# A change to a kernel

A Trainium2 kernel in Tile. Each change is traced through the code before it is run; then its result is given, and at the end why.

## The inputs

From the reference program:

~~~python
D_MODEL = 1024
BATCH = 1
SEQ = 128
DEPTH = 1
DEC_BATCH = 1
DEC_SEQ = 2048
PAST_LEN = 256
GRID_W = 64
D_MIX = D_MODEL
D_REC = D_MIX // 2
D_POOL = D_MIX - D_REC
REC_HEADS = 4
REC_DK = D_REC // REC_HEADS
REC_DV = D_REC // REC_HEADS
CHUNK = 32
POOL_WINDOWS = (2, 4, 8, 16)
POOL_GROUPS = len(POOL_WINDOWS)
POOL_GW = D_POOL // POOL_GROUPS
D_IN = 5 * D_REC + D_POOL
D_FF = -(-8 * D_MODEL // (3 * 256)) * 256
DEEPNORM_ALPHA = (2.0 * DEPTH) ** 0.25
DEEPNORM_BETA = (8.0 * DEPTH) ** -0.25
LN_EPS = 1e-5
RMS_EPS = 1e-6
kernel_name = "hymba_hgrn2_pool_dit_step"
_first_inputs = setup_inputs
_narrow_inputs = setup_inputs
~~~

The reference program's inputs, by name, type and shape:

~~~text
x_prompt: float32 [1, 128, 1024]
x_sample: float32 [1, 2048, 1024]
state_hgrn_fwd: float32 [1, 1, 4, 128, 128]
state_hgrn_bwd: float32 [1, 1, 4, 128, 128]
c: float32 [1, 1024]
c_ctx: float32 [1024]
w_mod: float32 [1, 1024, 6144]
b_mod: float32 [1, 6144]
w_in: float32 [1, 1024, 3072]
lb_fwd_raw: float32 [2, 512]
lb_bwd_raw: float32 [2, 512]
hgrn_norm_g: float32 [1, 128]
pool_w: float32 [1, 4, 128, 128]
pool_scale: float32 [1, 512]
w_out: float32 [1, 1024, 1024]
ln1_g: float32 [1, 1024]
ln1_b: float32 [1, 1024]
w_ffn_gate: float32 [1, 1024, 2816]
w_ffn_up: float32 [1, 1024, 2816]
w_ffn_down: float32 [1, 2816, 1024]
ln2_g: float32 [1, 1024]
ln2_b: float32 [1, 1024]
~~~

## The kernel

This version passes the check below. Parts that the changes do not touch are left out, as marked.

~~~python
from contextlib import ExitStack
import concourse.bass as bass
import concourse.tile as tile
from concourse import mybir
from concourse._compat import with_exitstack
F32 = mybir.dt.float32
F32R = mybir.dt.float32r
I32 = mybir.dt.int32
AF = mybir.ActivationFunctionType
ALU = mybir.AluOpType
PSUM = bass.MemoryType.PSUM
DRAM = bass.MemoryType.DRAM
P = 128
D = 1024
KT = 8
NS = 16
NT = 17
T = NT * P
H = 4
DFF = 2816
NF = DFF // P
ALPHA = 2.0 ** 0.25
LN_EPS = 1e-5
RMS_EPS = 1e-6
POOLW = (2, 4, 8, 16)
GR, GC = 32, 64
WINS = [(0, 3), (3, 3), (6, 3), (9, 3), (12, 3), (15, 2)]
NW = 3 * P
LAG = 1
DP = 400
FK = 4
WB = 6
RB3 = 6
LA = 5
EP = 2
EW = 3
XP = 400
PADD = (1, 1, 1, 1)
PLO = (0, 0, 0, 0, 0, 0, 0)
# ... lines 40 to 43 left out
VB = 6
XB = 1
YB = 2
VG = ((0, 1), (2,))
TL = 6
UQ = lambda nc: nc.scalar
UB = 6
PL = 2
PS = 20
MS = 0
MP = 0
WOP = False
YLP = True
NOWV = 2
EC = (1, 1, 1, 1, 1, 3)
TT = (0, 1, 1, 1, 1, 0)
PO = (0, 0)
HB = 9
RB = {"zk": 6, "sq": 5}
OWIN = [(0, 3), (3, 3), (6, 3), (9, 3), (12, 3), (15, 2)]
SBS = [(0, 384), (768, 384), (1536, 320)]
NP = NF // 2
PCS = [[[(0, b + h * n, n)] for h in range(2)] for b, n in SBS[:2]]
PCS.append([[(0, 1536 + 256 * h, 256), (256, NS * P + 64 * h, 64)] for h in range(2)])
DWIN = [(0, 4), (4, 4), (8, 4), (12, 3), (15, 2)]
def f(ap):
    return ap.bitcast(F32)
@with_exitstack
def body(ctx: ExitStack, tc: tile.TileContext, xT, x, wmT, bmT, cc, w_in, w_v, w_u, lbf, lbb, ng, pw, ps,
# ... lines 73 to 75 left out
    V, A, G, PE, SY = nc.vector, nc.scalar, nc.gpsimd, nc.tensor, nc.sync
    dram = ctx.enter_context(tc.tile_pool(name="dram", bufs=1, space=DRAM))
    sq_d = dram.tile([H, P, T], F32, name="sq_d")
    v_d = dram.tile([T, H * P], F32, name="v_d")
    ob_d = dram.tile([H, P, NT, P], F32, name="ob_d")
    u_d = dram.tile([H, P, T], F32, name="u_d")
    y_d = [dram.tile([KT, P, n * P], F32, name=f"y_d{w}") for w, (_, n) in enumerate(WINS)]
    h2_d = [[dram.tile([KT, P, n], F32, name=f"h2_d{i}{h}") for h in range(2)] for i, (_, n) in enumerate(SBS)]
    t_d = [[dram.tile([4, P, n], F32, name=f"t_d{i}{q}") for q in range(4)] for i, (_, n) in enumerate(SBS)]
    x1_d = dram.tile([T, D], F32, name="x1_d")
    act_d = dram.tile([NF, P, T], F32, name="act_d")
    cp = ctx.enter_context(tc.tile_pool(name="const", bufs=1))
    ident = cp.tile([P, P], F32, name="ident")
    ones = cp.tile([P, P], F32, name="ones")
    V.memset(ones, 1.0)
    mhalf = cp.tile([P, 4], F32, name="mhalf")
    V.memset(mhalf, -0.5)
    mod = cp.tile([P, 2, 48], F32, name="mod")
    bm = cp.tile([P, 48], F32, name="bm")
    def split(hi, lo, src, pool=False, after=None):
        c_ = A.activation(hi, src, AF.Copy)
        if after is not None:
            order(c_, after)
        if pool:
            G.tensor_tensor(lo, src, f(hi), op=ALU.subtract)
        else:
            V.tensor_tensor(lo, src, f(hi), op=ALU.subtract)
    def mm3(out, w, m, start, stop):
        PE.matmul(out, w[0], m[0], start=start, stop=False)
        PE.matmul(out, w[0], m[1], start=False, stop=False)
        PE.matmul(out, w[1], m[0], start=False, stop=stop)
    def gate_row(o_, dgp, pps, i, j0, nm):
        for hh in range(2):
            ps_ = pps(f"gbp{nm}{hh}")
            for j in range(4):
                dg = dgp.tile([P, P], F32, tag="dg", name=f"dg{nm}{hh}{j}", bufs=1)
                c_ = j0 + 4 * hh + j
                V.tensor_scalar(dg, ident, mod[:, i, c_:c_ + 1], None, op0=ALU.mult)
                PE.matmul(ps_[:, j * P:j * P + P], ones, dg, start=True, stop=True)
            A.activation(o_[:, hh * 512:hh * 512 + 512], ps_, AF.Copy)
    R = "tile"
    keep = tc.keep_in_program_order
    def order(later, earlier):
        tc.add_manual_dep(later.ins, earlier.ins.name,
                          mybir.DependencyInfo(mybir.DependencyClass.NoSync, mybir.DependencyReason.DATA),
                          reason="function table order")
    sg = ExitStack()
    wst = sg.enter_context(tc.tile_pool(name="wst", bufs=2, reuse_waits=R))
    sa = ExitStack()
    sw = ExitStack()
    wA = sw.enter_context(tc.tile_pool(name="wA", bufs=16, reuse_waits=R))
    with ExitStack() as sx:
        hp = sx.enter_context(tc.tile_pool(name="hp", bufs=HB, reuse_waits=R))
        xp = sx.enter_context(tc.tile_pool(name="xp", bufs=3, reuse_waits=R))
        sB = ExitStack()
        cbp = sB.enter_context(tc.tile_pool(name="cbp", bufs=1, side="right", reuse_waits=R))
        cbt = [cbp.tile([P, D], F32, name=f"cb{i}") for i in range(2)]
        def cond(i):
            SY.dma_start(cbt[i], cc[i:i + 1, :].broadcast_to([P, D]))
            A.activation(cbt[i], cbt[i], AF.Silu)
        cond(0)
        def modcol(wt, j, i, jk=None):
            if jk is None:
                jk = cbp.tile([P, D], mybir.dt.bfloat16, tag="jkg", name=f"jk{j}_{i}")
            return V.scalar_tensor_tensor(out=jk, in0=wt, scalar=1.0, in1=cbt[i], op0=ALU.mult, op1=ALU.mult,
                                          accum_out=mod[:, i, j:j + 1])
        def modcol_p(wt, j, i):
            G.tensor_tensor(wt, wt, cbt[i], op=ALU.mult)
        def modacc(wt, j):
            return A.activation(wt, wt, AF.Copy, accum_out=mod[:, 1, j:j + 1])
        def modfin(eng, i, j, n, add):
            m_ = mod[:, i, j:j + n]
            eng.tensor_tensor(m_, m_, bm[:, j:j + n], op=ALU.add)
            if add:
                eng.tensor_scalar(m_, m_, add, None, op0=ALU.add)
        def hcalc(hi, lo, xs, k, ci):
            sc = mod[:, ci, 8 + k:9 + k]
            sh = mod[:, ci, k:k + 1]
            A.activation(hi, xs, AF.Identity, scale=sc, bias=sh)
            V.tensor_scalar(xs, xs, sc, sh, op0=ALU.mult, op1=ALU.add)
            hl[0] = V.tensor_tensor(lo, xs, f(hi), op=ALU.subtract)
# ... lines 157 to 159 left out
        def hwin(w, sw):
            t0, n = WINS[w]
            N = n * P
            hs = []
            for k in range(KT):
                xs = xp.tile([P, NW], F32, tag="xs", name=f"xs{sw}_{w}_{k}")
                hlast[0] = SY.dma_start(xs[:, :N], xT[k, :, t0 * P:t0 * P + N])
                hi = hp.tile([P, NW], F32R, tag="hhi", name=f"hhi{sw}_{w}_{k}")
                lo = hp.tile([P, NW], F32R, tag="hlo", name=f"hlo{sw}_{w}_{k}")
# ... lines 169 to 173 left out
        def load_m(m, after=None):
            st = wst.tile([P, KT, P], F32, tag="wst", name=f"st{m}")
            SY.dma_start(st, w_in[m])
            hi = wA.tile([P, KT, P], F32R, tag="wA", name=f"wmh{m}")
            lo = wA.tile([P, KT, P], F32R, tag="wA", name=f"wml{m}")
            split(hi, lo, st, after=after)
            return hi, lo
        with ExitStack() as s0:
            up = s0.enter_context(tc.tile_pool(name="up", bufs=1, reuse_waits=R))
            uh = s0.enter_context(tc.tile_pool(name="uh", bufs=2, reuse_waits=R))
            uacc = s0.enter_context(tc.tile_pool(name="uacc", bufs=8, space=PSUM, reuse_waits=R))
            wu, wmt = [], {}
            def uscale(us, ps_, m, c0, N):
                L = min(N, NS * P - c0)
                i_ = A.activation(us[:, :L], ps_[:, :L], AF.Copy, scale=1.0 / POOLW[m] ** 2)
                if L < N:
                    i_ = A.activation(us[:, L:N], ps_[:, L:N], AF.Copy, scale=1.0 / POOLW[m])
                return i_
            su = ExitStack()
            usp = su.enter_context(tc.tile_pool(name="usp", bufs=4, side="right", reuse_waits=R))
            for bi, segs in enumerate((((0, 512), (512, 512)), ((1024, 512), (1536, 384)))):
                W = sum(n for _, n in segs)
                pss = {}
                for m in range(H):
                    for si, (c0, N) in enumerate(segs):
                        pss[m, si] = uacc.tile([P, 512], F32, tag="ua", name=f"ua{bi}_{m}_{si}")[:, :N]
                for k in range(KT):
                    hi = uh.tile([P, D], F32R, tag="uhi", name=f"uhi{bi}_{k}")[:, :W]
                    lo = uh.tile([P, D], F32R, tag="ulo", name=f"ulo{bi}_{k}")[:, :W]
                    if bi == 0:
                        for j, add in ((k, 0.0), (8 + k, 1.0)):
                            wt = wA.tile([P, D], F32, tag="wA", name=f"wm{j}")
# ... lines 206 to 212 left out
                    if bi == 0:
                        st = wst.tile([P, H * P], F32, tag="wst", name=f"stu{k}")
                        SY.dma_start(st, w_u[k])
                        wuh = up.tile([P, H * P], F32R, name=f"wuh{k}")
                        wul = up.tile([P, H * P], F32R, name=f"wul{k}")
# ... lines 218 to 220 left out
                    xs = uh.tile([P, D], F32, tag="uxs", name=f"uxs{bi}_{k}", bufs=2)[:, :W]
# ... lines 222 to 243 left out
                if bi == 0:
                    us = [usp.tile([P, D], F32, tag="us", name=f"us{bi}_{m}") for m in range(H)]
                    su.close()
                    wB = sB.enter_context(tc.tile_pool(name="wB", bufs=1, side="right", reuse_waits=R))
                else:
                    us = [uh.tile([P, D], F32R if m > 1 else F32, tag=t_, name=f"us{bi}_{m}", bufs=2)[:, :W]
# ... lines 250 to 258 left out
            for k in range(KT):
                st = wst.tile([P, H * P], F32, tag="wst", name=f"stv{k}")
                SY.dma_start(st, w_v[k])
                hi = wB.tile([P, H * P], F32R, name=f"wvh{k}")
                lo = wB.tile([P, H * P], F32R, name=f"wvl{k}")
# ... lines 264 to 267 left out
            uw = [uacc.tile([P, 512], F32, tag="ua", name=f"ua2_{m}") for m in range(2 * H)][H:]
            for m in range(H):
# ... lines 270 to 274 left out
                us = uh.tile([P, 2 * P], F32, tag="us", name=f"us2_{m}")
# ... lines 276 to 281 left out
        for nm, src in (("lbf", lbf), ("lbb", lbb)):
            r = cp.tile([P, 2, H], F32, name=f"{nm}r")
            SY.dma_start(r, src)
            mx = cp.tile([P, H], F32, name=f"{nm}m")
# ... lines 286 to 291 left out
            lb_ = cp.tile([P, H], F32, name=f"{nm}t")
            V.tensor_tensor(lb_, r[:, 0], mx, op=ALU.mult)
            om_ = cp.tile([P, H], F32, name=f"{nm}o")
            V.tensor_scalar(om_, lb_, -1.0, 1.0, op0=ALU.mult, op1=ALU.add)
            nm_ = cp.tile([P, H], F32, name=f"{nm}n")
            V.tensor_scalar(nm_, om_, -1.0, None, op0=ALU.mult)
            small[nm] = (lb_, om_, nm_)
        ngt = cp.tile([P, 1], F32, name="ngt")
        SY.dma_start(ngt, ng)
        SY.dma_start(ident, ident_in)
        acc = sa.enter_context(tc.tile_pool(name="acc", bufs=3, space=PSUM, reuse_waits=R))
        rps = sx.enter_context(tc.tile_pool(name="rps", bufs=1, space=PSUM, reuse_waits=R))
        rp = sx.enter_context(tc.tile_pool(name="rp", bufs=2, reuse_waits=R))
        sft = [rp.tile([P, 3, P], F32, name=f"sf{i}", bufs=1) for i in range(2)]
        seg = rp.tile([P, P], F32, name="seg", bufs=1)
        V.memset(seg, 1.0)
        V.memset(seg[:, ::32], 0.0)
        xbanks = [rps.tile([P, 3, P], F32, name=f"xbank{i}") for i in range(2)]
# ... lines 310 to 312 left out
        mask = rp.tile([P, 3, P], I32, tag="mask", name="mkb", bufs=1)
        SY.dma_start(mask, mkb)
        def gemm_fm(wm_, hs, N, nm):
            ps_ = acc.tile([P, NW], F32, tag="acc", name=f"a{nm}")
            for k in range(KT):
                hi, lo = hs[k]
                mm3(ps_[:, :N], (wm_[0][:, k], wm_[1][:, k]), (hi[:, :N], lo[:, :N]), k == 0, k == KT - 1)
            return ps_[:, :N]
        def gemm_pair(wms, hs, N, nms):
            ps_ = [acc.tile([P, NW], F32, tag="acc", name=f"a{nm}")[:, :N] for nm in nms]
            for k in range(KT):
                hi, lo = hs[k]
                for wm_, p_ in zip(wms, ps_):
                    mm3(p_, (wm_[0][:, k], wm_[1][:, k]), (hi[:, :N], lo[:, :N]), k == 0, k == KT - 1)
            return ps_
        sfi = [0]
        lastexp = [None]
        def rt(tag, nm, N=NW, **kw):
            return rp.tile([P, NW], F32, tag=tag, name=f"{tag}{nm}", **kw)[:, :N]
        def batch(zs, rs, N, cs, u):
            lb_, om_, nm_ = cs
            tab = []
# ... lines 335 to 352 left out
        def rec(hd, w, k_, b_, sq, vt, fwd, u):
            t0, n = WINS[w]
            N = n * P
# ... lines 356 to 360 left out
            L = b4[:, :, :, e]
            pt = rp.tile([P, 3, 11], F32, tag="pt", name=f"pt{u}")[:, :n]
# ... lines 363 to 388 left out
            qs = rp.tile([P, 3, 2, 32], F32, tag="q64", name=f"q64{u}")[:, :n]
            ks = rp.tile([P, 3, 2, 32], F32, tag="k64", name=f"k64{u}")[:, :n]
# ... lines 391 to 398 left out
            def bc(a, j):
                return a.unsqueeze(3).to_broadcast([P, n, j, 32])
            E = G if fwd and PO[1] else V
# ... lines 402 to 406 left out
        def rec_pe(args, S):
# ... lines 408 to 425 left out
            kps = rps.tile([P, 3, P], F32, tag="tr", name=f"kps{u}")
            ksb = rp.tile([P, 3, P], F32, tag="ksb", name=f"ksb{u}", bufs=1)
            ups = rps.tile([P, 3, P], F32, tag="ups", name=f"ups{u}")
            ops = rps.tile([P, 3, P], F32, tag="ops", name=f"ops{u}")
            seq = list(range(n)) if fwd else list(range(n - 1, -1, -1))
            def last(t):
                return (t0 + t) == (NS - 1 if fwd else 0)
# ... lines 433 to 439 left out
            for t in seq:
# ... lines 441 to 447 left out
                if not last(t):
                    sn = rp.tile([P, P], F32, tag=f"S{hd}", name=f"S{u}_{t}")
# ... lines 450 to 457 left out
        def states(src, nm):
            S = {}
            for hd in range(H):
                S[hd] = rp.tile([P, P], F32, tag=f"S{hd}", name=f"S0{nm}{hd}")
                SY.dma_start(S[hd], src[0, 0, hd])
            return S
# ... lines 464 to 466 left out
        def late1(args, heads):
            w, ks_, bs, qs_, vw = args
            t0, n = WINS[w]
            for hd in heads:
                SY.dma_start(sq_d[hd, :, t0 * P:t0 * P + n * P], qs_[hd])
                q1.append(rec(hd, w, ks_[hd], bs[hd], qs_[hd], vw[:, :, hd * P:hd * P + P], False, f"b{w}_{hd}"))
                late1pe(LAG)
        q1 = []
        def late1pe(lag):
            if len(q1) > lag:
                a_ = q1.pop(0)
                hd, w = a_[:2]
                t0, n = WINS[w]
                o_ = rec_pe(a_, S1)
                ob = rp.tile([P, 3, P], F32, tag="ob", name=f"ob{w}_{hd}")
                A.activation(ob[:, :n], o_, AF.Copy)
                SY.dma_start(ob_d[hd, :, t0:t0 + n], ob[:, :n])
        pend = None
        for w in range(len(WINS) - 1, -1, -1):
            t0, n = WINS[w]
            N = n * P
# ... lines 488 to 490 left out
            vw = rp.tile([P, 3, H * P], F32, tag="vw", name=f"vw{w}")
            for grp in VG:
                grp = [t for t in grp if t < n]
                pv = [acc.tile([P, H * P], F32, tag="acc", name=f"av{w}_{t}") for t in grp]
# ... lines 495 to 502 left out
            for hd in range(H):
# ... lines 504 to 515 left out
                for j in now:
                    wt = wst.tile([P, D], F32, tag="wst", name=f"wm{j}")
# ... lines 518 to 535 left out
        gbp = ctx.enter_context(tc.tile_pool(name="gbp", bufs=1, side="right", reuse_waits=R))
        gb00 = gbp.tile([P, D], F32, tag="gb", name="gb00")
        sB = ExitStack()
        rp2 = sx.enter_context(tc.tile_pool(name="rp2", bufs=2, reuse_waits=R))
        pp = sB.enter_context(tc.tile_pool(name="pp", bufs=2, side="right", reuse_waits=R))
        pwt = pp.tile([P, H, P], F32, name="pwt", bufs=1)
        SY.dma_start(pwt, pw)
        pst = pp.tile([P, H], F32, name="pst", bufs=1)
        SY.dma_start(pst, ps)
        edt = pp.tile([P, H, 16], F32, name="edt", bufs=1)
        SY.dma_start(edt, edge.unsqueeze(0).broadcast_to([P, H, 16]))
        lastpow = [None]
        def after(i_):
            if lastpow[0] is not None:
                order(i_, lastpow[0])
        def gadd(a, b):
            after(G.tensor_tensor(a, a, b, op=ALU.add))
        def gmul(a, b):
            after(G.tensor_tensor(a, a, b, op=ALU.mult))
        units = []
        def pool_units(gi):
            w = POOLW[gi]
            h = w // 2
            R_, C = GR + h, GC + h
            st = {}
            def begin():
                st["b"] = pp.tile([P, R_, C], F32, tag="big", name=f"big{gi}", bufs=1)
# ... lines 563 to 565 left out
                line = pp.tile([P, P + 8], F32, tag="line", name=f"line{gi}", bufs=1)[:, :P + h]
# ... lines 567 to 576 left out
            def cols(r0):
                big = st["b"]
                rs = slice(r0, r0 + 8)
                m = 1
                while m < w:
                    gadd(big[:, rs, :C - m], big[:, rs, m:])
                    m *= 2
                gmul(big[:, rs, :h], edt[:, gi, 0:h].unsqueeze(1).to_broadcast([P, 8, h]))
                if h > 1:
                    gmul(big[:, rs, GC - h + 1:GC], edt[:, gi, 8:8 + h - 1].unsqueeze(1).to_broadcast([P, 8, h - 1]))
            def rows(c0):
                big = st["b"]
                cs = slice(c0, c0 + 16)
                m = 1
                while m < w:
                    gadd(big[:, :R_ - m, cs], big[:, m:, cs])
                    m *= 2
                gmul(big[:, :h, cs], edt[:, gi, 0:h].unsqueeze(2).to_broadcast([P, h, 16]))
                if h > 1:
                    gmul(big[:, GR - h + 1:GR, cs], edt[:, gi, 8:8 + h - 1].unsqueeze(2).to_broadcast([P, h - 1, 16]))
            def out(c0):
                N = min(384, T - c0)
                ua = pp.tile([P, 384], F32, tag="ua", name=f"ua{gi}_{c0}", bufs=UB)
                SY.dma_start(ua[:, :N], u_d[gi, :, c0:c0 + N])
                L = min(N, NS * P - c0)
                u3 = ua[:, :L].rearrange("p (r c) -> p r c", c=GC)
                A.activation(ua[:, :L], ua[:, :L], AF.Copy, scale=float(w * w))
                after(G.tensor_tensor(u3, st["b"][:, c0 // GC:c0 // GC + L // GC, :GC], u3, op=ALU.subtract))
                if L < N:
                    A.activation(ua[:, L:N], ua[:, L:N], AF.Copy, scale=float(w))
                    after(G.tensor_tensor(ua[:, L:N], st["l"][:, :P], ua[:, L:N], op=ALU.subtract))
                pq.append((slot[0], gi, c0, N, ua))
# ... lines 609 to 617 left out
        def pool_mm(lag=0):
            while pq and pq[0][0] <= slot[0] - lag:
                _, gi, c0, N, ua = pq.pop(0)
                pp_ = acc.tile([P, 384], F32, tag="acc", name=f"pp{gi}_{c0}")
                PE.matmul(pp_[:, :N], pwt[:, gi], ua[:, :N], start=True, stop=True)
                yo = pp.tile([P, 384], F32, tag="yo", name=f"yo{gi}_{c0}")
                A.activation(yo[:, :N], pp_[:, :N], AF.Copy, scale=pst[:, gi:gi + 1])
                SY.dma_start(y_d[c0 // NW][4 + gi], yo[:, :N])
# ... lines 626 to 630 left out
        def pool_step(final=False):
            pool_mm(0 if final else PL)
            slot[0] += 1
            n_, c_ = 0, 0.0
            while units and (final or (n_ < 3 and c_ < 5.6 and spent[0] < poolT * slot[0] / PS)):
                c, fn, out_ = units.pop(0)
                fn()
                n_ += out_
                spent[0] += c
                c_ += c
        fin2 = []
        def late2b():
            if not fin2:
                return
            w, hd, osb, sg_ = fin2.pop(0)
            t0, n = WINS[w]
            c0 = t0 * P
            yps = rps.tile([P, 3, P], F32, tag="tr", name=f"yps{w}_{hd}")
            for t in range(n):
                PE.transpose(yps[:, t], osb[:, t], ident)
            V.scalar_tensor_tensor(out=sg_, in0=yps[:, :n].rearrange("p a b -> p (a b)"), scalar=ngt[:, 0:1],
                                   in1=sg_, op0=ALU.mult, op1=ALU.mult)
            SY.dma_start(y_d[w][hd], sg_)
        def late2(args, heads):
            w, ks_, bs, gs, vw = args
            t0, n = WINS[w]
            N = n * P
            c0 = t0 * P
            for hd in heads:
                sq = rp2.tile([P, NW], F32, tag="sql", name=f"sql{w}_{hd}")[:, :N]
                SY.dma_start(sq, sq_d[hd, :, c0:c0 + N])
                q2.append((rec(hd, w, ks_[hd], bs[hd], sq, vw[:, :, hd * P:hd * P + P], True, f"f{w}_{hd}"), gs[hd]))
                late2pe(LAG)
        q2 = []
        def late2pe(lag):
            if len(q2) > lag:
# ... lines 667 to 669 left out
                ob = rp.tile([P, 3, P], F32, tag="ob", name=f"ob2{w}_{hd}")
                SY.dma_start(ob[:, :n], ob_d[hd, :, t0:t0 + n])
                o_ = rec_pe(a_, S2)
                osb = rp2.tile([P, 3, P], F32, tag="osb", name=f"osb{w}_{hd}")
                V.tensor_tensor(osb[:, :n], o_, ob[:, :n], op=ALU.add)
                ss = rp2.tile([P, 3], F32, tag="ss", name=f"ss{w}_{hd}")
                for t in range(n):
                    jk = rp2.tile([P, P], F32, tag="sqj", name=f"sqj{w}_{hd}_{t}", bufs=1)
# ... lines 678 to 689 left out
        for w in range(len(WINS)):
            t0, n = WINS[w]
            N = n * P
# ... lines 693 to 696 left out
            vw = rp.tile([P, 3, H * P], F32, tag="vw", name=f"vw2{w}")
            SY.dma_start(vw[:, :n], v_d[c0:c0 + N, :].rearrange("(t p) e -> p t e", p=P))
            if w == 2:
                gate_row(gb00, gbp, lambda nm: acc.tile([P, 512], F32, tag="acc", name=nm), 0, 16, "00")
            if w == 1:
                late1pe(0)
                if not S2:
                    S2.update(states(s0f, "f"))
                    mask = rp.tile([P, 3, P], I32, tag="mask", name="mkf", bufs=1)
                    SY.dma_start(mask, mkf)
                    for i in range(2):
                        sft[i] = rp2.tile([P, 3, P], F32, name=f"sff{i}", bufs=1)
                        V.memset(sft[i], 0.0)
            zs, gs = [], []
            for hd in range(H):
# ... lines 712 to 725 left out
                if w == len(WINS) - 1:
                    for k in (2 * hd, 2 * hd + 1):
                        st = wst.tile([P, D], F32, tag="wst", name=f"wos{k}")
                        SY.dma_start(st, w_out[k])
                        hi = wA.tile([P, D], F32R, tag="wA", name=f"woh{k}")
                        lo = wA.tile([P, D], F32R, tag="wA", name=f"wol{k}")
# ... lines 732 to 738 left out
        tep = ctx.enter_context(tc.tile_pool(name="tep", bufs=1, side="right", reuse_waits=R))
        ys_ = []
        for k in range(KT):
            xs = xp.tile([P, NW], F32, tag="xs", name=f"yxs{k}")
            SY.dma_start(xs, y_d[0][k])
            hi = hp.tile([P, NW], F32R, tag="hhi", name=f"yxh{k}")
            lo = hp.tile([P, NW], F32R, tag="hlo", name=f"yxl{k}")
            split(hi, lo, xs)
            ys_.append((hi, lo))
        y3p = sx.enter_context(tc.tile_pool(name="y3p", bufs=1, reuse_waits=R))
        st = wst.tile([P, KT, P], F32, tag="wst", name="y3st")
        SY.dma_start(st, y_d[1][:, :, 0:P].rearrange("k p t -> p k t"))
        y3h = y3p.tile([P, KT, P], F32R, name="y3h")
        y3l = y3p.tile([P, KT, P], F32R, name="y3l")
# ... lines 753 to 755 left out
        def early(c):
            t, hh = c // 2, c % 2
            if hh == 0 and t < 3:
                tte.append(tep.tile([P, D], F32, tag=f"te{t}", name=f"tte{t}"))
            cs = slice(hh * 512, hh * 512 + 512)
            ps_ = acc.tile([P, 512], F32, tag="acc", name=f"oe{t}_{hh}")
            for k in range(KT):
                yk = (y3h[:, k], y3l[:, k]) if t == 3 else [a[:, t * P:t * P + P] for a in ys_[k]]
                mm3(ps_, yk, (wo[k][0][:, cs], wo[k][1][:, cs]), k == 0, k == KT - 1)
            if t == 3:
                ps3.append(ps_)
                return
            V.tensor_tensor(tte[t][:, cs], ps_, gb00[:, cs], op=ALU.mult)
        ei = 0
        for hd, ne in enumerate(EC):
            late2b()
            if hd < H:
                late2(pend, [hd])
            elif hd == H:
                late2pe(0)
            for _ in range(ne):
                early(ei)
                ei += 1
    def rstd(var, st_pool, nm):
        rs = st_pool.tile([P, 1], F32, tag="rs", name=f"rs{nm}")
        G.tensor_scalar(rs, var, LN_EPS, None, op0=ALU.add)
        G.tensor_tensor(rs, rs, mhalf[:, 0:1], op=ALU.pow)
        return rs
    def stats(t, st_pool, nm):
        st = st_pool.tile([P, 2, 6], F32, tag="st", name=f"st{nm}")
        for hh in range(2):
            V.bn_stats(st[:, hh], t[:, hh * 512:hh * 512 + 512])
        mv = st_pool.tile([P, 2], F32, tag="mv", name=f"mv{nm}")
        V.bn_aggr(mv, st)
        return mv, rstd(mv[:, 1:2], st_pool, nm)
    xo, raw, wop_, chain, out3 = {}, {}, {}, {}, {}
    cq = []
    lastx = [None]
    held = [None]
    def hold(i_):
        if held[0] is not None:
            order(i_, held[0])
    def combos(sb, pool, tag, nb):
        n = SBS[sb][1]
        a_d, b_d = h2_d[sb]
        for kt in range(4):
            t_ = pool.tile([P, 4, NW], F32, tag=tag, name=f"cx{sb}_{kt}", bufs=nb)[:, :, :n]
            a, b, c, d = (t_[:, q] for q in range(4))
            def load(a=a, b=b, c=c, d=d, kt=kt):
                for t, src in ((a, a_d[kt]), (b, b_d[kt]), (d, b_d[kt + 4]), (c, a_d[kt + 4])):
                    hold(SY.dma_start(t, src))
            def calc(a=a, b=b, c=c, d=d):
                G.tensor_tensor(a, b, a, op=ALU.subtract)
                G.tensor_tensor(b, d, b, op=ALU.subtract)
                G.tensor_tensor(d, d, a, op=ALU.subtract)
                G.tensor_tensor(c, c, d, op=ALU.subtract)
            def store(a=a, b=b, c=c, d=d, kt=kt):
                for q, t in ((0, a), (2, b), (1, d), (3, c)):
                    SY.dma_start(t_d[sb][q][kt], t)
            cq.extend((load, calc, store))
            yield
    def xprep(sb, o):
        n = SBS[sb][1]
        src = (h2_d[sb][0][0:4], t_d[sb][0], t_d[sb][1], h2_d[sb][0][4:8], t_d[sb][2], h2_d[sb][1][4:8], t_d[sb][3])[o]
        hl = [[], []]
        tl = []
        if o < 3:
            ts_ = [(x2p if o == 2 else xor).tile([P, 4, NW], F32R, tag="x2" if o == 2 else f"x{c}{o}",
                                                 name=f"x{c}{sb}_{o}", bufs=2 if o == 2 else 1)[:, :, :n] for c in "hl"]
            tl = [[a[:, c:c + 2] for a in ts_] for c in (0, 2)]
        else:
            tl = [[wA.tile([P, 2, NW], F32R, tag="wA", name=f"x{c}{sb}_{o}_{q}")[:, :, :n] for c in "hl"]
                  for q in range(2)]
        for c in range(2):
            st = wst.tile([P, 2, n], F32, tag="wst", name=f"xst{sb}_{o}_{c}")
            lastx[0] = SY.dma_start(st, src[2 * c:2 * c + 2].rearrange("k p t -> p k t"))
            split(tl[c][0], tl[c][1], st)
            for a, b in zip(hl, tl[c]):
                a += [b[:, 0], b[:, 1]]
        xo[sb, o] = hl
    ri = [0]
    def getraw(key):
        if key not in raw:
            sb, j, i, q = key
            if ri[0] < 0:
                tag = ("yhi", "ylo", "yst")[-ri[0] % 3]
                r = yp_.tile([P, KT * P], F32, tag=tag, name=f"raw{sb}_{j}_{i}_{q}", bufs=2)
                ri[0] -= 1
            else:
                r = wst.tile([P, KT * P], F32, tag="wst", name=f"raw{sb}_{j}_{i}_{q}")
            SY.dma_start(r, w_gu[NP * q + j, i].rearrange("p k m -> p (k m)"))
            raw[key] = r
        return raw[key]
    def wprep(sb, j, p, i):
        def add(q, out, a, b, op):
            (G if PADD[q] else V).tensor_tensor(out, a, b, op=op)
        r = [getraw((sb, j, i, q)) for q in range(1 if p == 0 else 2)]
        half = lambda q, h: r[q][:, h * 512:h * 512 + 512]
        key = (sb, j, i)
        if p == 0:
            src = half(0, 0)
        elif p == 1:
            src = chain[key] = gs_.tile([P, 512], F32, tag="sa", name=f"sa{sb}_{j}_{i}", bufs=2)
            add(0, src, half(1, 0), half(1, 1), ALU.add)
        elif p == 2:
            src = chain[key]
            add(1, src, src, half(0, 0), ALU.subtract)
        elif p == 3:
            src = half(0, 1)
        elif p == 4:
            src = gs_.tile([P, 512], F32, tag="s3", name=f"s3{sb}_{j}_{i}", bufs=1)
            add(2, src, half(0, 0), half(1, 0), ALU.subtract)
        elif p == 5:
            src = chain[key]
            add(3, src, half(0, 1), src, ALU.subtract)
        else:
            src = half(1, 1)
        hi = gw.tile([P, 512], F32R, tag="gwh", name=f"gwh{sb}_{j}_{p}_{i}")
        lo = gw.tile([P, 512], F32R, tag="gwl", name=f"gwl{sb}_{j}_{p}_{i}")
        split(hi, lo, src, PLO[p])
        wop_[sb, j, p, i] = (hi, lo)
    def product(sb, j, p, cp_):
        n = SBS[sb][1]
        for i in range(2):
            key = (sb, j, i)
            nm = f"{sb}_{j}_{i}"
            st = out3.setdefault(key, {})
            pool_ = (acc, gacc, gacc, acc, gacc, gacc, acc)[p]
            ps_ = pool_.tile([P, 512], F32, tag="acc" if pool_ is acc else "ga", name=f"g{p}{nm}")[:, :n]
            wh_, wl_ = wop_.pop((sb, j, p, i))
            xh_, xl_ = xo[sb, p]
            for kt in range(4):
                c = slice(kt * P, kt * P + P)
                PE.matmul(ps_, wh_[:, c], xh_[kt], start=kt == 0, stop=False)
                PE.matmul(ps_, wh_[:, c], xl_[kt], start=False, stop=False)
                PE.matmul(ps_, wl_[:, c], xh_[kt], start=False, stop=kt == 3)
            if p < 2:
                st[p] = gs_.tile([P, NW], F32, tag=f"c{p}", name=f"c{p}{nm}", bufs=2)[:, :n]
                A.activation(st[p], ps_, AF.Copy)
                continue
            if p == 2:
                u2 = st[2] = cp_.tile([P, NW], F32, tag="c2", name=f"c2{nm}", bufs=2)[:, :n]
                V.tensor_tensor(u2, ps_, st[0], op=ALU.add)
                w5 = st[3] = cp_.tile([P, NW], F32, tag="c3", name=f"c3{nm}", bufs=2)[:, :n]
                G.tensor_tensor(w5, u2, st[1], op=ALU.add)
                continue
            f_, tok = ((0, 0), (1, 1), (0, 1), (1, 0))[p - 3]
            v = cp_.tile([P, NW], F32, tag="v", name=f"v{p}{nm}", bufs=VB)[:, :n]
            V.tensor_tensor(v, ps_, st[(0, 3, 3, 2)[p - 3]], op=ALU.add)
            if p == 4:
                V.tensor_tensor(st[2], ps_, st[2], op=ALU.add)
            if i == 0:
                g_ = v
                A.activation(g_, v, AF.Silu)
                out3[sb, j, "g", p] = g_
            else:
                g_ = out3.pop((sb, j, "g", p))
                V.tensor_tensor(g_, v, g_, op=ALU.mult)
                for l0, g0, m in PCS[sb][tok]:
                    SY.dma_start(act_d[NP * f_ + j, :, g0:g0 + m], g_[:, l0:l0 + m])
    seq = [(sb, j, p) for sb in range(len(SBS)) for j in range(NP) for p in range(7)]
    ahead = [EW]
    def wahead(q):
        while ahead[0] < min(len(seq), q):
            for i in range(2):
                wprep(*seq[ahead[0]], i)
            ahead[0] += 1
    gw = sg.enter_context(tc.tile_pool(name="gw", bufs=WB, side="right", reuse_waits=R))
    gs_ = sg.enter_context(tc.tile_pool(name="gs", bufs=2, side="right", reuse_waits=R))
    x2p = sg.enter_context(tc.tile_pool(name="x2p", bufs=2, side="right", reuse_waits=R))
    xor = sg.enter_context(tc.tile_pool(name="xor", bufs=1, side="right", reuse_waits=R))
    gacc = sa.enter_context(tc.tile_pool(name="gacc", bufs=5, space=PSUM, reuse_waits=R))
    yp_ = sw.enter_context(tc.tile_pool(name="yp", bufs=YB, reuse_waits=R))
    with ExitStack() as sx:
        op = sx.enter_context(tc.tile_pool(name="op", bufs=4, reuse_waits=R))
        wp = sx.enter_context(tc.tile_pool(name="wop2", bufs=1, reuse_waits=R))
        l1 = wp.tile([P, 2, KT], F32, name="l1")
        SY.dma_start(l1, ln1T)
        ab = wp.tile([P, 2, 2, KT], F32, name="ab")
# ... lines 935 to 941 left out
        def trans(ks_):
            if not tq:
                return
            w, t0, n, xns = tq[0]
            N = n * P
# ... lines 947 to 949 left out
            for k in ks_:
                tp = gacc.tile([P, 512], F32, tag="ga", name=f"tp{w}_{k}")
                ho = op.tile([P, NW], F32, tag="ho", name=f"ho{w}_{k}", bufs=2)
# ... lines 953 to 963 left out
        for w, (t0, n) in enumerate(OWIN):
            N = n * P
            c0 = t0 * P
            xns = []
            if w == 3:
                gb0.append(tep.tile([P, D], F32, tag="te0", name="gb01"))
                gate_row(gb0[1], gbp, lambda nm: acc.tile([P, 512], F32, tag="acc", name=nm), 1, 16, "01")
# ... lines 971 to 976 left out
            for t in range(n):
# ... lines 978 to 980 left out
                tt = tte[t0 + t] if t0 + t < 3 else op.tile([P, D], F32, tag="tt", name=f"tt{w}_{t}", bufs=4)
                if not early_:
                    yst = yp_.tile([P, KT, P], F32, tag="yst", name=f"yst{w}_{t}", bufs=2)
                    o_ = (t0 + t) % 3 * P
                    SY.dma_start(yst, y_d[(t0 + t) // 3][:, :, o_:o_ + P].rearrange("k p t -> p k t"))
                    yhi = yp_.tile([P, KT, P], F32R, tag="yhi", name=f"yhi{w}_{t}")
                    ylo = yp_.tile([P, KT, P], F32R, tag="ylo", name=f"ylo{w}_{t}")
                    split(yhi, ylo, yst)
                if w < 2:
                    xr = x2p.tile([P, 4, NW], F32, tag="x2", name=f"xr{w}_{t}").rearrange("p a b -> p (a b)")[:, :D]
                else:
                    xr = tep.tile([P, D], F32, tag=f"te{1 + xi[0] % 2}", name=f"xr{w}_{t}")
                    xi[0] += 1
                SY.dma_start(xr, x[r0:r0 + P, :])
                for hh in range(2):
                    cs = slice(hh * 512, hh * 512 + 512)
                    if t0 + t == 3:
                        V.tensor_tensor(tt[:, cs], ps3[hh], gb00[:, cs], op=ALU.mult)
                    elif not early_:
                        if hh == 0:
                            ps_ = acc.tile([P, 512], F32, tag="acc", name=f"oa{w}_{t}_{hh}")
                        else:
                            ps_ = gacc.tile([P, 512], F32, tag="ga", name=f"oa{w}_{t}_{hh}")
                        for k in range(KT):
                            mm3(ps_, (yhi[:, k], ylo[:, k]),
                                (wo[k][0][:, cs], wo[k][1][:, cs]), k == 0, k == KT - 1)
                        V.tensor_tensor(tt[:, cs], ps_, gb0[ci][:, cs], op=ALU.mult)
                    if t == TT[w]:
                        trans(range(4 * hh, 4 * hh + 4))
# ... lines 1010 to 1015 left out
            if w == 1:
                cgen = combos(0, x2p, "x2", 2)
            if w > 1:
                for _ in range(3 if w < 4 else 0):
                    next(cgen, None)
                    while cq:
                        cq.pop(0)()
# ... lines 1023 to 1031 left out
    with ExitStack() as sx:
        ap_ = sx.enter_context(tc.tile_pool(name="gact", bufs=2, reuse_waits=R))
        cgen = None
        for q, (sb, j, p) in enumerate(seq):
            if q < EP:
                continue
            wahead(q + 1 + LA)
            product(sb, j, p, ap_)
            if j == NP - 1 and sb + 1 < len(SBS):
                xprep(sb + 1, p)
            if sb == 0 and p == 0 and j in (2, 5):
                cgen = combos(1 if j == 2 else 2, ap_, "cx", 1)
            if cgen is not None and p % 2 == 0:
                if not cq:
                    next(cgen, None)
                if cq:
                    cq.pop(0)()
            if sb == 1 and j == 2 and p == 0:
                gb1 = [gbp.tile([P, D], F32, tag="gb", name="gb10"), tep.tile([P, D], F32, tag="te0", name="gb11")]
                for i in range(2):
                    gate_row(gb1[i], gbp, lambda nm: acc.tile([P, 512], F32, tag="acc", name=nm), i, 40, f"1{i}")
                lr = []
                for i in range(2):
                    r = tep.tile([P, D], F32, tag=f"te{1 + i}", name=f"l2r{i}")
                    hold(SY.dma_start(r, ln2r[i:i + 1, :].broadcast_to([P, D])))
                    lr.append(r)
    sa.close()
    sw.close()
    sg.close()
    with ExitStack() as sx:
        wh = sx.enter_context(tc.tile_pool(name="dwh", bufs=3, reuse_waits=R))
        ap_ = sx.enter_context(tc.tile_pool(name="dact", bufs=4, reuse_waits=R))
        wp = sx.enter_context(tc.tile_pool(name="dw", bufs=1, reuse_waits=R))
        op = sx.enter_context(tc.tile_pool(name="dop", bufs=2, reuse_waits=R))
        acc = sx.enter_context(tc.tile_pool(name="dacc", bufs=8, space=PSUM, reuse_waits=R))
        wd = {}
        def gain(xr):
            G.tensor_tensor(xr, xr, gbr[0], op=ALU.mult)
            G.tensor_tensor(xr, xr, gbr[1], op=ALU.add)
        def finish_a(w, t, tt, xr):
            keep(V.tensor_tensor(tt, tt, xr, op=ALU.add))
            mv, rs = stats(tt, op, f"2_{w}_{t}")
            half.append((w, t, tt, mv, rs))
        def finish_b():
            w, t, tt, mv, rs = half.pop(0)
            t0, n = DWIN[w]
            r0 = (t0 + t) * P
            dst = yp[0] if t0 + t == NS else ys[0, r0:r0 + P, :]
            keep(V.tensor_scalar(tt, tt, mv[:, 0:1], rs, op0=ALU.subtract, op1=ALU.mult))
            G.tensor_tensor(tt, tt, lr[0], op=ALU.mult)
            G.tensor_tensor(tt, tt, lr[1], op=ALU.add)
            SY.dma_start(dst, tt)
        def finish_now(w, t, tt, xr, pss_, g_):
# ... lines 1085 to 1087 left out
            st = op.tile([P, 2, 6], F32, tag="st", name=f"st2_{w}_{t}")
# ... lines 1089 to 1093 left out
            mv = op.tile([P, 2], F32, tag="mv", name=f"mv2_{w}_{t}")
# ... lines 1095 to 1108 left out
        todo, half = [], []
        for w, (t0, n) in enumerate(DWIN):
            N = n * P
            c0 = t0 * P
            pss = [[acc.tile([P, 512], F32, tag="da", name=f"da{w}_{t}_{hh}") for hh in range(2)] for t in range(n)]
# ... lines 1114 to 1116 left out
            for kk, grp in enumerate(groups):
                ops = []
                for k in grp:
                    hpri = tc.high_priority(offset=DP if w == 0 and k < 3 else 0)
                    hpri.__enter__()
                    if w == 0:
                        wd[k] = wp.tile([P, D], F32, tag=f"wd{k}", name=f"wd{k}")
                        SY.dma_start(wd[k], w_dn[k])
                    q = k - (NF - tail) if final else -1
                    if q >= 0:
                        whi, wlo = (wp.tile([P, D], F32R, tag=f"wd{2 * q + i}", name=f"wt{i}_{k}") for i in range(2))
                    else:
                        whi = wh.tile([P, D], F32R, tag="whi", name=f"whi{w}_{k}")
                        wlo = wh.tile([P, D], F32R, tag="wlo", name=f"wlo{w}_{k}")
                    split(whi, wlo, wd[k])
                    st = ap_.tile([P, 512], F32, tag="as", name=f"as{w}_{k}")[:, :N]
                    SY.dma_start(st, act_d[k, :, c0:c0 + N])
                    if q >= 0:
                        if q % 2 == 0:
                            at4 = wp.tile([P, 4, 2 * P], F32R, tag=f"wd{2 * tail + q // 2}", name=f"at4_{k}")
                        ahi, alo = at4[:, q % 2 * 2], at4[:, q % 2 * 2 + 1]
                    else:
                        ahi = ap_.tile([P, 512], F32R, tag="ahi", name=f"ahi{w}_{k}")[:, :N]
                        alo = ap_.tile([P, 512], F32R, tag="alo", name=f"alo{w}_{k}")[:, :N]
# ... lines 1141 to 1157 left out
            if w == 0:
                gbr = []
                for i in range(2):
                    r = wp.tile([P, D], F32, name=f"l1r{i}")
# ... lines 1162 to 1164 left out
            for t in range(n):
                ci = 1 if t0 + t == NS else 0
                r0 = (t0 + t) * P
                xr = op.tile([P, D], F32, tag="xr2", name=f"xr2{w}_{t}", bufs=4)
                SY.dma_start(xr, x1_d[r0:r0 + P, :])
                tt = op.tile([P, D], F32, tag="tt2", name=f"tt2{w}_{t}", bufs=5)
# ... lines 1171 to 1222 left out
_OUTS = [((1, 128, 1024), 'float32'), ((1, 2048, 1024), 'float32'),
         ((1, 1, 4, 128, 128), 'float32'), ((1, 1, 4, 128, 128), 'float32')]
def kernel(**inputs):
# ... lines 1226 to 1232 left out
    for name, a in _layout(inputs).items():
        a = _np.ascontiguousarray(a)
        arrays[f"in_{name}_dram"] = a
        args.append(nc.dram_tensor(f"in_{name}_dram", a.shape, _mybir.dt.from_np(a.dtype), kind="ExternalInput").ap())
    for i, (shape, dtype) in enumerate(_OUTS):
        dt = _mybir.dt.from_np(_np.dtype(dtype))
        args.append(nc.dram_tensor(f"out_{i}_dram", shape, dt, kind="ExternalOutput").ap())
# ... lines 1240 to 1244 left out
~~~

## The check

Each version is built for the chip and then run in the instruction-level simulator with its race detector on. The run must end, and the outputs must be finite and agree with the reference within bounds. A version can fail by a data race, a semaphore race, a deadlock, NaN or inf, wrong values, a read of memory that it has not written, or a refusal by the build. The simulator fills memory that was never written with NaN and refuses most reads of bytes that still belong to an earlier tile. Tile gives a tile its slot at its first write; tiles of one tag take their slots in the order in which the code first writes them, while other ready work may be reordered; a deadlock over slots is found when the kernel is built.

## Change 1, to the kernel above

~~~diff
--- before.py
+++ after.py
@@ -1,4 +1,5 @@
 from contextlib import ExitStack
+from itertools import chain as chainit
 import concourse.bass as bass
 import concourse.tile as tile
 from concourse import mybir
@@ -795,28 +796,33 @@
     def hold(i_):
         if held[0] is not None:
             order(i_, held[0])
-    def combos(sb, pool, tag, nb):
-        n = SBS[sb][1]
+    def combos(sb, pool, tag, nb, parts=1):
+        m = SBS[sb][1] // parts
         a_d, b_d = h2_d[sb]
-        for kt in range(4):
-            t_ = pool.tile([P, 4, NW], F32, tag=tag, name=f"cx{sb}_{kt}", bufs=nb)[:, :, :n]
-            a, b, c, d = (t_[:, q] for q in range(4))
-            def load(a=a, b=b, c=c, d=d, kt=kt):
+        for kt, h in ((k, h) for k in range(4) for h in range(parts)):
+            cs = slice(h * m, h * m + m)
+            if parts > 1:
+                t_ = pool.tile([P, D], F32, tag=tag, name=f"cx{sb}_{kt}_{h}")
+                a, b, c, d = (t_[:, q * m:q * m + m] for q in range(4))
+            else:
+                t_ = pool.tile([P, 4, NW], F32, tag=tag, name=f"cx{sb}_{kt}", bufs=nb)
+                a, b, c, d = (t_[:, q, :m] for q in range(4))
+            def load(a=a, b=b, c=c, d=d, kt=kt, cs=cs):
                 for t, src in ((a, a_d[kt]), (b, b_d[kt]), (d, b_d[kt + 4]), (c, a_d[kt + 4])):
-                    hold(SY.dma_start(t, src))
+                    hold(SY.dma_start(t, src[:, cs]))
             def calc(a=a, b=b, c=c, d=d):
                 G.tensor_tensor(a, b, a, op=ALU.subtract)
                 G.tensor_tensor(b, d, b, op=ALU.subtract)
                 G.tensor_tensor(d, d, a, op=ALU.subtract)
                 G.tensor_tensor(c, c, d, op=ALU.subtract)
-            def store(a=a, b=b, c=c, d=d, kt=kt):
+            def store(a=a, b=b, c=c, d=d, kt=kt, cs=cs):
                 for q, t in ((0, a), (2, b), (1, d), (3, c)):
-                    SY.dma_start(t_d[sb][q][kt], t)
+                    SY.dma_start(t_d[sb][q][kt][:, cs], t)
             cq.extend((load, calc, store))
             yield
     def xprep(sb, o):
         n = SBS[sb][1]
-        src = (h2_d[sb][0][0:4], t_d[sb][0], t_d[sb][1], h2_d[sb][0][4:8], t_d[sb][2], h2_d[sb][1][4:8], t_d[sb][3])[o]
+        src = (h2_d[sb][0][0:4], t_d[sb][0], h2_d[sb][0][4:8], t_d[sb][1], t_d[sb][2], h2_d[sb][1][4:8], t_d[sb][3])[o]
         hl = [[], []]
         tl = []
         if o < 3:
@@ -858,10 +864,10 @@
             src = chain[key] = gs_.tile([P, 512], F32, tag="sa", name=f"sa{sb}_{j}_{i}", bufs=2)
             add(0, src, half(1, 0), half(1, 1), ALU.add)
         elif p == 2:
+            src = half(0, 1)
+        elif p == 3:
             src = chain[key]
             add(1, src, src, half(0, 0), ALU.subtract)
-        elif p == 3:
-            src = half(0, 1)
         elif p == 4:
             src = gs_.tile([P, 512], F32, tag="s3", name=f"s3{sb}_{j}_{i}", bufs=1)
             add(2, src, half(0, 0), half(1, 0), ALU.subtract)
@@ -893,17 +899,16 @@
                 st[p] = gs_.tile([P, NW], F32, tag=f"c{p}", name=f"c{p}{nm}", bufs=2)[:, :n]
                 A.activation(st[p], ps_, AF.Copy)
                 continue
-            if p == 2:
-                u2 = st[2] = cp_.tile([P, NW], F32, tag="c2", name=f"c2{nm}", bufs=2)[:, :n]
-                V.tensor_tensor(u2, ps_, st[0], op=ALU.add)
-                w5 = st[3] = cp_.tile([P, NW], F32, tag="c3", name=f"c3{nm}", bufs=2)[:, :n]
-                G.tensor_tensor(w5, u2, st[1], op=ALU.add)
+            c0, c1 = st[0], st[1]
+            if p == 3:
+                V.tensor_tensor(c0, ps_, c0, op=ALU.add)
+                G.tensor_tensor(c1, c0, c1, op=ALU.add)
                 continue
-            f_, tok = ((0, 0), (1, 1), (0, 1), (1, 0))[p - 3]
+            f_, tok = {2: (0, 0), 4: (1, 1), 5: (0, 1), 6: (1, 0)}[p]
             v = cp_.tile([P, NW], F32, tag="v", name=f"v{p}{nm}", bufs=VB)[:, :n]
-            V.tensor_tensor(v, ps_, st[(0, 3, 3, 2)[p - 3]], op=ALU.add)
+            V.tensor_tensor(v, ps_, c1 if p in (4, 5) else c0, op=ALU.add)
             if p == 4:
-                V.tensor_tensor(st[2], ps_, st[2], op=ALU.add)
+                V.tensor_tensor(c0, ps_, c0, op=ALU.add)
             if i == 0:
                 g_ = v
                 A.activation(g_, v, AF.Silu)
@@ -1039,9 +1044,9 @@
             product(sb, j, p, ap_)
             if j == NP - 1 and sb + 1 < len(SBS):
                 xprep(sb + 1, p)
-            if sb == 0 and p == 0 and j in (2, 5):
-                cgen = combos(1 if j == 2 else 2, ap_, "cx", 1)
-            if cgen is not None and p % 2 == 0:
+            if sb == 0 and p == 0 and j == 1:
+                cgen = chainit(combos(1, wst, "wst", 2, 2), combos(2, wst, "wst", 2, 2))
+            if cgen is not None and (p % 2 == 0 if sb == 0 else j < NP - 1):
                 if not cq:
                     next(cgen, None)
                 if cq:
~~~

### Trace

**Step 1. Hunks in order.**
- Import: adds `chainit`; `body` keeps its own dictionary `chain`.
- `combos`: adds `parts`. With `parts > 1` it takes `[P, D]` tiles of the caller's pool and tag, cut into four strips of `m` columns. Loads and stores slice the DRAM columns by `cs`.
- `xprep`: sources 2 and 3 of the tuple are exchanged (`h2_d[sb][0][4:8]`, `t_d[sb][1]`).
- `wprep`: branches p==2 and p==3 are exchanged.
- `product`: tags `c2`, `c3` disappear; `c0` and `c1` in `gs_` are updated in place at p==3; outputs come at p = 2, 4, 5, 6.
- Main loop: one chained generator starts at sb 0, j 1, in pool `wst`, tag `wst` (2 slots), with a new stepping condition.

**Step 2. Names and Python scoping.** Is `chain` shadowed at the call `chainit(combos(...), combos(...))`? No, the alias is distinct from the dictionary `chain`. `wst` is bound once in `body` and closes with `sg.close()` after the loop. The inner generator `((k, h) for k in range(4) for h in range(parts))` closes over the parameter `parts`. In `load` and `store`, `kt` and `cs` are bound as defaults, so a later loop turn does not alter them. Closed.

**Step 3. Shapes in `combos`.** For sb 1, n = 384, m = 192, strips at 0, 192, 384, 576, ending at 768 of 1024. For sb 2, n = 320, m = 160, ending at 640. `cs` is 0:m, then m:2m, which covers n exactly in both cases. For sb 0, parts = 1, m = 384 = NW, and `t_[:, q, :m]` is the former view. A `wst` slot already holds `KT * P` = 1024 floats, so it does not grow. Names `cx{sb}_{kt}_{h}` are distinct. Each strip is written by its own DMA before `calc` reads it. `calc` and `store` name only the four strips, never the tail of the tile, so no unwritten byte is read.

**Step 4. Do the product operands still match?** Formerly product 2 was (chain minus half(0,0)) times `t_d[1]`, and product 3 was half(0,1) times `h2_d[0][4:8]`. Now `wprep` at p 2 gives half(0,1), and `xprep` index 2 gives `h2_d[sb][0][4:8]`. At p 3 they give chain minus half(0,0) and `t_d[sb][1]`. Both sides moved together. At p 5, `add(3, src, half(0, 1), src, ...)` takes `chain[key]`, already subtracted at p 3. At p 1 the chain value was split before the p 3 overwrite, and that write-after-read is on one tracked tile. Match holds.

**Step 5. Output sums.** Let Pk be the old product numbers.
- New p 2: ps = old P3; v = P3 + c0 = P3 + P0, token half (0,0), as before.
- New p 3: ps = old P2; c0 = P2 + P0 (old u2); c1 = c0 + P1 (old w5).
- p 4: v = P4 + c1, (1,1); then c0 = P4 + u2. Old st[2] was the same.
- p 5: v = P5 + c1, (0,1). p 6: v = P6 + c0, (1,0).

The order of c0 at p 4 is right: v reads c1, not c0. The sums are the old ones, roundings included.

**Step 6. Legality of the in-place forms.** `V.tensor_tensor(c0, ps_, c0)` has one PSUM and one SBUF input, and the Trainium skill's PSUM page allows at most one PSUM tensor input. Output equals the SBUF input with the same pattern. `G.tensor_tensor(c1, c0, c1)` is all SBUF, so GpSimd does not touch PSUM. G reads c0 at p 3 and V rewrites c0 at p 4: two engines, but both accesses are on one pool tile, so a wait is generated for the write-after-read.

**Step 7. Lifetimes of `c0`, `c1`.** Each has 2 slots, one per i. Formerly c0 died at p 3; now it lives to p 6. Does the next j block? product(j+1, 0, 0) writes the third c0 tile. Its slot is freed by product(j, 6, 0), whose V add needs the p 6 matmuls, c0 and a `v` slot, all from work issued earlier. PSUM `acc` has three slots: p 6 takes two, p 0 of the next j takes the third and then the first p 6 slot, freed by V without needing any new c0. The graph is acyclic. `v`, 6 slots, sees the same number of tiles per j, four p with two i each. The two early products (EP = 2) are p 0 and 1, which use only `gs_`.

**Step 8. `xprep` for sb 0.** Its calls are in left-out lines. Could index 3, now `t_d[0][1]`, be read before it is stored? `combos(0, x2p, "x2", 2)` is drained by `while cq` at w 2 (three) and w 3 (the fourth). Index 3 lands in `wA`, whose 16 slots hold the 16 `wo` tiles still read by the matmuls of w 4 and 5. That places the index 3 split behind the last matmuls on those `wo` tiles; the load that reads `t_d[0][1]` stays behind the stores if its call is traced after them. The call line itself is not printed, so this keeps a small residue. For index 2, which formerly read `t_d`, the new source is written earlier still.

**Step 9. Who else holds `wst` in the loop?** `getraw` takes `wst` unless `ri[0] < 0`. Four raws per j stay live until p 5 or 6, so two `wst` slots cannot carry them; the printed code can progress only with the `yp_` branch, which once entered never leaves since `ri[0] -= 1`. Any raw of j 0 in `wst` ends at the latest with its wprep for p 6, index 6. At j 1, p 0 (q = 7) `wahead(13)` has already emitted it. Remaining users are `xst` and the new combos tiles.

**Step 10. Run the schedule.** In sb 0, p even gives 4 steps per j, so j 1 to 10 gives 40. There are 16 tiles of three steps, 48 in all. sb 1's tiles use steps 0 to 23, ending at j 6, p 6. sb 2's tiles start at j 7 and have 16 steps in sb 0. The remaining 8 run in sb 1 at j 0, p 0 to 6, and j 1, p 0. `xprep(1, p)` first runs at sb 0, j 10: all `t_d[1]` stores were issued before it. `xprep(2, p)` runs at sb 1, j 10, after the `t_d[2]` stores at j 1. The DRAM pieces are pool tiles, so the reads wait for the stores' completion, both column halves included. In later trips `next(cgen, None)` yields None and `cq` stays empty.

**Step 11. Can two `wst` slots jam?** Step 36 (j 10, p 0) loads tile 12 after `xprep(1, 0)`; calc comes at p 2, store at p 4. Meanwhile `xprep(1, 1..4)` write `xst` tiles. One slot is held by tile 12 and the other rotates, each `xst` freed by its split. Slots come from a free pool, so a free one suffices rather than a fixed turn. The split's destinations (`x..1`, `x2`, `wA`) are freed by product(0, 10, p), emitted just before. Tile 12's calc and store need nothing from `xst`. Tile 13 loads at p 6 after `xprep(1, 6)`, and stores at sb 1, p 1. In code order at most one combos tile is live. No cycle appears.

**Step 12. `hold` and space.** `hold` adds an order edge from an earlier instruction to a later load only, which cannot point backward. The `gact` pool loses `cx`, `c2` and `c3`; nothing grows.

**Step 13. Weighing.** No fault was followed to a failure. The riskiest new access is the `wst` sharing between combos tiles and `xst` at sb 0, j 10, closed by the second slot freed through `split(tl[c][0], tl[c][1], st)`. Next is the unseen sb 0 `xprep` order. The forecast is that the version passes.

Verdict before the run: it passes the check (chance of passing: 87 in 100).

### Result

The version passed the check.

## Why change 1 passed

A near version produced NaN or inf:

~~~text
NonfiniteError: t_d10_77 has 98304 nan elements, 100%
~~~

From that version to this one:

~~~diff
--- before.py
+++ after.py
@@ -1,3 +1,4 @@
 from contextlib import ExitStack
+from itertools import chain as chainit
 import concourse.bass as bass
 import concourse.tile as tile
@@ -1044,7 +1045,7 @@
             if j == NP - 1 and sb + 1 < len(SBS):
                 xprep(sb + 1, p)
-            if sb == 0 and p == 0 and j in (1, 6):
-                cgen = combos(1 if j == 2 else 2, wst, "wst", 2, 2)
-            if cgen is not None and p % 2 == 0:
+            if sb == 0 and p == 0 and j == 1:
+                cgen = chainit(combos(1, wst, "wst", 2, 2), combos(2, wst, "wst", 2, 2))
+            if cgen is not None and (p % 2 == 0 if sb == 0 else j < NP - 1):
                 if not cq:
                     next(cgen, None)
~~~

The weakest place is the coupling between combination tiles and their reader. `xprep(1, p)` reads `t_d[1]` at sb 0, j 10, and nothing else in the printed code writes it. `chainit(combos(1, ...), combos(2, ...))`, started once at j 1, names both blocks and exhausts the first before the second.

At four steps per j, the 24 steps of sb 1 end at j 6. The 24 of sb 2 take 16 steps in sb 0 and 8 more under `j < NP - 1`, ending at sb 1, j 1. That precedes `xprep(2, p)` at j 10.

The near version started at `j in (1, 6)` but kept `combos(1 if j == 2 else 2, ...)`. j is never 2 there, so both generators fill `t_d[2]` and none fills `t_d[1]`. The message names `t_d10_77`; `name=f"t_d{i}{q}"` gives the name `t_d10` to `t_d[1][0]`, which `xprep(1, 1)` reads. Its 98304 elements equal 2 × 128 × 384, one `src[2 * c:2 * c + 2]` load of `xprep`, all NaN.

By count, correcting the block number alone would still leave a hole: j 1 to 5 give 20 steps of 24, so the eighth tile would be dropped (not run).

The deciding rule is that DRAM must be written before it is read. The check's description supplies the NaN fill, and the code shows the missing writer.

On a chip. No chip run of this version is shown, and a pass in the simulator leaves that open.

The trace in hindsight. The forecast was right. Step 10 decided it: 40 steps in sb 0, 48 needed, sb 1 finished at j 6, the last 8 steps in sb 1, all before the matching `xprep`. Recounted, these agree. Steps 4 and 5, on the exchanged operands and the in-place sums, also agree with the code. Step 8 rested on left-out `xprep` calls for sb 0, and step 9 inferred the unseen switch of `ri[0]`. The pass settles both doubts for the simulator, together with the two-slot question of step 11.

To carry over. When a change moves the loop trip that starts a producer, recheck every selector that tests the old trip number, then count the producer's steps for each block up to the first read of that block.
